# A change to a kernel

A Trainium2 kernel in Tile. Each change is traced through the code before it is run; then its result is given, and at the end why.

## The inputs

From the reference program:

~~~python
D_MODEL = 1024
BATCH = 1
SEQ = 256
DEPTH = 2
CHUNK = 64
HEAD_DIM = 128
EPS = 1e-6
N_HEADS_A = 4
A_WIDTH = N_HEADS_A * HEAD_DIM
IDX_HEADS = 8
IDX_DIM = 64
IDX_TOPK_MAX = 256
N_HEADS_B = 4
GLA_DK = 64
GLA_DV = 128
GLA_GATE_RANK = 16
GLA_TAU = 16.0
B_WIDTH = N_HEADS_B * GLA_DV
N_HEADS_C = 8
C_WIDTH = N_HEADS_C * HEAD_DIM
SB_QBLOCK = 128
ROPE_THETA = 500000.0
ROPE_FRACTION = 4
D_FF = 4 * D_MODEL
N_EVEN = (DEPTH + 1) // 2
N_ODD = DEPTH // 2
AB_SIZES = (
    A_WIDTH, A_WIDTH, A_WIDTH,
    IDX_HEADS * IDX_DIM, IDX_DIM, IDX_HEADS,
    N_HEADS_B * GLA_DK, N_HEADS_B * GLA_DK,
    B_WIDTH,
    GLA_GATE_RANK,
    B_WIDTH,
)
AB_PROJ = sum(AB_SIZES)
DEPTH_2 = 1
N_META = 16
FOURIER_GROUPS = 4
FOURIER_GROUP_DIM = 128
FOURIER_WIDTH = FOURIER_GROUPS * FOURIER_GROUP_DIM
CONV_HEADS = 8
CONV_HEAD_DIM = 64
CONV_WIDTH = CONV_HEADS * CONV_HEAD_DIM
CONV_TAPS = 3
N_BRANCHES = 2
D_FF_2 = 2816
RMS_EPS = 1e-6
_drawn_inputs = setup_inputs
def setup_inputs(seed=0):
    out = dict(first_inputs(seed))
    for name, value in second_inputs(seed + 1).items():
        if name != "x":
            out[name + "_2"] = value
    return out
def setup_inputs(seed=0):
    import zlib
    import numpy as np
    out = dict(_drawn_inputs(seed))
    spreads = {}
    factors = {'gq_a': 8.0,
     'gk_a': 8.0,
     'g_gla': 4.907,
     'gq_c': 8.0,
     'gk_c': 8.0,
     'g_mix_pre_2': 3.952,
     'b_gates_2': 25.782,
     'conv_b_mix_2': 64.0,
     'g_mix_post_2': 6.33,
     'g_ffn_pre_2': 4.785,
     'conv_b_ffn_2': 26.752,
     'g_ffn_post_2': 27.361}
    for name, (base, spread) in spreads.items():
        noise = np.random.default_rng([zlib.crc32(name.encode()), seed]).standard_normal(out[name].shape)
        drawn = base * np.exp(spread * noise) if base else spread * noise
        out[name] = __import__('jax').numpy.asarray(drawn.astype(out[name].dtype))
    for name, factor in factors.items():
        out[name] = (out[name] * factor).astype(out[name].dtype)
    return out
~~~

## The kernel

This version passes the check below. Parts that the changes do not touch are left out, as marked.

~~~python
import math
from contextlib import ExitStack
import numpy as np
import concourse.bass as bass
import concourse.tile as tile
from concourse import mybir
from concourse._compat import with_exitstack
F32 = mybir.dt.float32
F32R = mybir.dt.float32r
I32 = mybir.dt.int32
AF = mybir.ActivationFunctionType
ALU = mybir.AluOpType
PSUM = bass.MemoryType.PSUM
P = 128
D = 1024
T = 256
# ... lines 17 to 21 left out
NU = L2 - T0
# ... lines 23 to 26 left out
NEG = -3.0e38
# ... lines 28 to 47 left out
def _constants():
# ... lines 49 to 79 left out
    for lv in GLA_LEVELS:
        m = (s // (2 * lv) == t // (2 * lv)) & (s % (2 * lv) < lv) & (t % (2 * lv) >= lv)
        m = m.reshape(P, P // (2 * lv), 2, lv)[:, :, 1, :].reshape(P, 64)
        put(f"g{lv}", np.concatenate([m, m], axis=1).astype(np.float32))
# ... lines 84 to 91 left out
    for name, full in (("cl", np.cos(ang)), ("sl", -np.sin(ang))):
# ... lines 93 to 95 left out
        for part, a in enumerate((high, full - high)):
# ... lines 97 to 108 left out
        self.flush, self.need, self.gens, self.before = flush, need, gens, before
        self.after, self.tiles, self.soon, self.w = after, tiles, soon, None
@with_exitstack
def tile_two_blocks(ctx, tc, A, out, upto=None):
    nc = tc.nc
    ctx.enter_context(tc.manual_schedule())
    V, S, PE, G = nc.vector, nc.scalar, nc.tensor, nc.gpsimd
# ... lines 116 to 119 left out
    turns = {"ax": 0, "bx": 0}
    def bank(tag):
        if tag in turns:
            turns[tag] ^= 1
            tag = ("ba" if tag == "ax" else "dc")[turns[tag]]
        return psum.tile([P, 512], F32, name="aux_" + tag, tag="aux_" + tag, bufs=1)
# ... lines 126 to 169 left out
        src = st.sel(st.chunk.t)
# ... lines 171 to 176 left out
    def pre_hi(st, part=slice(None)):
        if st.w is None:
            alloc(st)
        wh, wl, src = st.w
        S.activation(wh[:, part], src[:, part], AF.Copy)
    def pre_lo(st, part=slice(None)):
        wh, wl, src = st.w
        V.tensor_tensor(wl[:, part], src[:, part], wh[:, part].bitcast(F32), op=ALU.subtract)
    def run():
# ... lines 186 to 206 left out
        for j in range(4):
            part = slice(2 * j, 2 * j + 2)
# ... lines 209 to 271 left out
        V.tensor_tensor(dst_l, src, dst_h.bitcast(F32), op=ALU.subtract)
    work = ctx.enter_context(tc.tile_pool(name="work", bufs=1))
    def square(j, src, n):
# ... lines 275 to 277 left out
        sq = work.tile([P, L2], F32, name="sq", tag="sq", bufs=2)
        S.activation(sq[:, :n], src, AF.Square)
        return sq
    def add_square(sq, n):
        if sq is not None:
            G.tensor_tensor(sqacc[:, :n], sqacc[:, :n], sq[:, :n], op=ALU.add)
    def first_squares():
        sq = []
        for m0 in range(0, KT, 2):
            t = box["tmp"]("pexp", 4).rearrange("p (m n) -> p m n", m=2)
            S.activation(t, hx[:, m0:m0 + 2, :], AF.Square)
            sq += [t[:, 0], t[:, 1]]
        yield
        acc = sqacc[:, :T]
        G.tensor_tensor(sq[0], sq[0], sq[1], op=ALU.add)
        G.tensor_tensor(sq[2], sq[2], sq[3], op=ALU.add)
        for j in (5, 6, 7):
            V.tensor_tensor(sq[4], sq[4], sq[j], op=ALU.add)
        V.tensor_tensor(acc, sq[0], sq[2], op=ALU.add)
        V.tensor_tensor(acc, acc, sq[4], op=ALU.add)
    def prep(m0, gname, lo=META, n=T, m=2):
        tiles = [(j, h[:, j, lo:lo + n]) for j in range(m0, m0 + m)]
        for j, src in tiles:
# ... lines 301 to 303 left out
        for j, src in tiles:
            V.scalar_tensor_tensor(xl[:, j, :n], src, pcol(gname, j), xh[:, j, :n].bitcast(F32),
                                   op0=ALU.mult, op1=ALU.subtract)
        for sq in sqs:
            add_square(sq, n)
# ... lines 309 to 313 left out
    def stats(n, natural=False, last=None, place=None):
# ... lines 315 to 319 left out
        if natural:
            for tt in range(2):
                PE.matmul(ps[:, n + tt:n + tt + 1], sqacc[:, tt * P:(tt + 1) * P], ones[:, 0:1],
                          start=False, stop=True, skip_group_check=True)
# ... lines 324 to 330 left out
        V.tensor_tensor(v, v, y, op=ALU.mult)
        V.tensor_tensor(v, v, y, op=ALU.mult)
        V.scalar_tensor_tensor(r, v, 1.5, y, op0=ALU.add, op1=ALU.mult)
        return r
    def head_rstd(ps, w, width, tag, bufs=1):
        r = width.tile([P, 512], F32, name=tag, tag=tag, bufs=bufs)
        S.activation(r[:, :w], ps[:, :w], AF.Ln, scale=1.0 / P, bias=epsc)
        S.activation(r[:, :w], r[:, :w], AF.Exp, scale=-0.5)
        return r
    def mmT(ps, wh, wl, bh, bl, start, stop, skip=False):
        nk = wh.shape[1]
        for j in range(nk):
            a, b = bh(j), bl(j)
            first, last = start and j == 0, stop and j == nk - 1
            PE.matmul(ps, wh[:, j, :], a, start=first, stop=False, skip_group_check=skip)
            PE.matmul(ps, wh[:, j, :], b, start=False, stop=False, skip_group_check=skip)
            PE.matmul(ps, wl[:, j, :], a, start=False, stop=last, skip_group_check=skip)
    def xmov(n):
        return (lambda k: xh[:, k, :n]), (lambda k: xl[:, k, :n])
    X256 = xmov(T)
    def together(gens):
        gens = list(gens)
        while gens:
            for g in list(gens):
                if next(g, "end") == "end":
                    gens.remove(g)
            if gens:
                yield
    def as_gen(f):
        g = f() if f else None
        if g is not None:
            yield from g
    def begin(f=None):
        def before():
            box["tiles"] = 0
            if f:
                f()
        return before
    def first_steps(ch, place, mov, post, before, after, soon=False):
        for q in range(4):
            def mm(wh, wl, q=q):
                for m in range(4):
                    o, first = place(m, q == 0)
                    c = slice(m * P, (m + 1) * P)
                    mmT(o, wh[:, :, c], wl[:, :, c], lambda j: mov[0](2 * q + j), lambda j: mov[1](2 * q + j),
                        q == 0 and first, q == 3, skip=True)
            steps.append(Step(ch, lambda t, q=q: t.rearrange("p (k n) -> p k n", n=512)[:, 2 * q:2 * q + 2, :], mm,
                              **(dict(post=post, flush=True, before=begin(before), after=after) if q == 3
                                 else dict(tiles=2 * q + 2, soon=soon and q == 0))))
    def two(t):
        return t.rearrange("p (m n) -> p m n", m=2)
    def bc(a, m):
        return a[:, None, :].to_broadcast([P, m, a.shape[1]])
    def mstep(ch, col, place, kcnt, mov, **kw):
        def sel(t):
            return t[:, :kcnt[0] * kcnt[1]].rearrange("p (k n) -> p k n", n=kcnt[1])[:, :, col:col + P]
        def mm(wh, wl):
            mmT(place(), wh, wl, mov[0], mov[1], True, True, skip=True)
        steps.append(Step(ch, sel, mm, **kw))
    def mixer_ab():
        w = A["w_ab"]
        es = ExitStack()
        pool = es.enter_context(tc.tile_pool(name="ab", bufs=1))
        cst = pool.tile([P, N_CST1], F32, name="cst")
        def const(name, lo=0, n=None):
            o, wd = _CST[name]
            return cst[:, o + lo:o + lo + (n or wd - lo)]
        wgu = pool.tile([P, 256], F32, name="wgu")
        def tl(name, shape, dt=F32, bufs=1):
            return pool.tile(shape, dt, name=name, tag=name, bufs=bufs)
        sm = tl("sm", [P, T])
        ikt = tl("ikt", [P, T])
        iqa = pool.tile([P, 4, T], F32, name="iqt", tag="iqpt")
        iqt = [iqa[:, 0:2, :], iqa[:, 2:4, :]]
        iwn = tl("iwn", [P, 16])
        qb, kb = tl("qb", [P, 2, T]), tl("kb", [P, 2, T])
        bcum = tl("bcum", [P, 2, T])
        vb, va = tl("vb", [P, 2, 512]), tl("va", [P, 2, 512])
        qa = [tl(f"qa{j}", [P, 2, T]) for j in range(2)]
        ka = [tl(f"ka{j}", [P, 2, T]) for j in range(2)]
        og = [tl(f"og{j}", [P, 2, T]) for j in range(2)]
        oh = tl("oh", [P, 8, T], F32R)
        ol = tl("ol", [P, 8, T], F32R)
        score = [tl("score0", [P, P]), tl("score1", [P, T])]
# ... lines 415 to 420 stand in the diff
            chunks[1].load()
            nc.sync.dma_start(cst[:, :N_CST0], A["cst"][:, :N_CST0])
            nc.sync.dma_start(wgu, A["wgu"])
        def later_loads():
            nc.sync.dma_start(cst[:, N_CST0:], A["cst"][:, N_CST0:N_CST1])
            nc.sync.dma_start(h[:, :, 0:META], A["metaT"])
        box["late_loads"], box["tmp"] = late_loads, tmp
        shufI = [(p + 8 if p < 8 else p - 8 if p < 16 else p) for p in range(32)]
        shufA = [(p + 16) % 32 for p in range(32)]
        def rope(x, sh, mask, name):
            p, m = x.shape[0], x.shape[1]
            def table(nm):
                return const(nm + name)[:p, None, :].to_broadcast([p, m, T])
            V.stream_shuffle(sh, x, mask)
            V.tensor_tensor(x, x, table("cos"), op=ALU.mult)
            V.tensor_tensor(sh, sh, table("sin"), op=ALU.mult)
            V.tensor_tensor(x, x, sh, op=ALU.add)
        c_sm = wchunk(w, 0, 8, C_SM, 128)
        c_iq = [wchunk(w, 0, 8, C_IQ + 256 * j, 256) for j in range(2)]
        at = {"qk": C_QB, "qa": C_QA, "ka": C_KA, "va": C_VA, "vb": C_VB, "og": C_OG}
        b = {}
        def half(key, j):
            def place():
                if j == 0:
                    b[key] = mmbank()
                return b[key][:, j * T:(j + 1) * T]
            return place
        def ev(dst, key, m=2):
            V.tensor_tensor(dst, two(b[key])[:, :m, :], bc(box["r"][:, :T], m), op=ALU.mult)
        def first_mm(wh, wl):
            mmT(half("sm", 0)(), wh, wl, X256[0], X256[1], True, True, skip=True)
        def second():
            box["r"] = stats(T, natural=True)
            box["rate"] = RATE_AB
        def sm_post():
            yield
            ev(sm[:, None, :], "sm", 1)
        steps.append(Step(c_sm, lambda t: t[:, :1024].rearrange("p (k n) -> p k n", n=P), first_mm, sm_post,
                          flush=True, gens=[("a", "ik", lambda: g_ik()), ("d", "gate", lambda: g_gate())]))
        k8 = (8, 512)
        for j in range(4):
            kw = {}
            if j % 2:
                def post(j=j):
                    ev(iqt[j // 2], f"iq{j // 2}")
                kw = dict(post=post)
                if j == 3:
                    kw["gens"] = [("a", "iqr", lambda: g_iq()), ("a", "idx", lambda: g_idx()), ("a", "topk", lambda: g_topk())]
            if j == 0:
                kw["after"] = second
            mstep(c_iq[j // 2], (j % 2) * P, half(f"iq{j // 2}", j % 2), (8, 256), X256, **kw)
        def heads(nm, ch, dsts, gn):
            for j in range(4):
                kw = {}
                if j % 2:
                    def post(j=j):
                        ev(dsts[j // 2], f"{nm}{j // 2}")
                    kw = dict(post=post, gens=[("bc"[j // 2], f"{nm}n{j // 2}", lambda j=j: g_qkn(dsts[j // 2], gn, j // 2))])
                    if nm == "ka" and j == 3:
                        kw["gens"] += [("b", "rope", lambda: g_rope()), ("b", "dsa", lambda: g_dsa())]
                mstep(ch, j * P, half(f"{nm}{j // 2}", j % 2), k8, X256, **kw)
        def qkb(ch):
            for j in range(4):
                kw = {}
                if j % 2:
                    def post(j=j):
                        if j == 1:
                            V.scalar_tensor_tensor(qb, two(b["qk0"]), 0.125, bc(box["r"][:, :T], 2),
                                                   op0=ALU.mult, op1=ALU.mult)
                        else:
                            ev(kb, "qk1")
                    kw = dict(post=post)
                    if j == 3:
                        kw["gens"] = [("d", "gla", lambda: g_gla()), ("d", "glao", lambda: g_glao())]
                mstep(ch, j * P, half(f"qk{j // 2}", j % 2), k8, X256, **kw)
        def natural(ch, dst, key):
            for q in range(4):
                def mm(wh, wl, q=q):
                    if q == 0:
                        b[key] = [mmbank(), mmbank()]
# ... lines 501 to 508 left out
                def post():
                    for tt in range(2):
                        S.activation(dst[:, tt, :], b[key][tt], AF.Copy, scale=box["r"][:, T + tt:T + tt + 1])
# ... lines 512 to 522 left out
        for i, nm in enumerate(ORDER):
# ... lines 524 to 528 left out
                heads("qa", ch, qa, "gq_a")
            elif nm == "ka":
                heads("ka", ch, ka, "gk_a")
            elif nm == "og":
                gates(ch)
            else:
                natural(ch, {"va": va, "vb": vb}[nm], nm)
            if i == 0:
                steps[n0].before = later_loads
        def g_ik():
            rope(sm[0:32, None, :], tmp("hr", 1)[0:32, None, :T], shufI, "I")
            yield 1.4
            x = bank("ax")
            PE.matmul(x[:, :T], const("dup"), sm, start=True, stop=True)
            for tt in range(2):
                PE.matmul(x[:, T + 8 * tt:T + 8 * tt + 8], sm[:, tt * P:(tt + 1) * P], const("sel"),
                          start=False, stop=True, skip_group_check=True)
            yield
            S.activation(ikt, x[:, :T], AF.Copy)
            V.tensor_scalar(iwn, x[:, T:T + 16], 0.125 * 8 ** -0.5, None, op0=ALU.mult)
            yield 0.1
        def g_iq():
            pk = two(tmp("ropes", 1))
            rows = [(pk[64 * (c % 2) + 32 * e:64 * (c % 2) + 32 * e + 32, c // 2], iqa[64 * e:64 * e + 32, c])
                    for c in range(4) for e in range(2)]
            for dst, src in rows:
                S.activation(dst, src, AF.Copy)
            yield
            rope(pk, two(tmp("hr", 1)), shufI, "I")
            yield 2.4
            for src, dst in rows:
                S.activation(dst, src, AF.Copy)
            yield
        def g_idx():
            def logits(rnd):
                bk = [bank("ax"), bank("ax")]
                n, q0 = (T, P) if rnd < 2 else (P, 0)
                for c in range(512 // n):
                    for e in range(2):
                        src = iqt[rnd][:, c] if rnd < 2 else iqt[c // 2][:, c % 2]
                        PE.matmul(bk[e][:, c * n:(c + 1) * n], src[64 * e:64 * e + 64, q0:q0 + P],
                                  ikt[64 * e:64 * e + 64, 0:n], start=c == 0, stop=True, skip_group_check=True)
                return bk
            def relu(bk):
                rl = []
                for e in range(2):
                    r = tmp("pexp", 4)
                    S.activation(r, bk[e], AF.Relu)
                    rl.append(r)
                return rl
            def gather(rnd, rl):
                n, x = (T, 1) if rnd < 2 else (P, 0)
                for c in range(512 // n):
                    for e in range(2):
                        hd = 2 * c + e + (4 if rnd == 1 else 0)
                        src, wt = rl[e][:, c * n:(c + 1) * n], iwn[:, 8 * x + hd:8 * x + hd + 1]
                        if hd == 0:
                            V.tensor_scalar(score[x], src, wt, None, op0=ALU.mult)
                        else:
                            V.scalar_tensor_tensor(score[x], src, wt, score[x], op0=ALU.mult, op1=ALU.add)
                        yield
            b0 = logits(0)
            yield
            r0 = relu(b0)
            b1 = logits(1)
            yield
            for _ in gather(0, r0):
                pass
            r1 = relu(b1)
            b2 = logits(2)
            yield 1.7
            r2 = relu(b2)
            sums = [gather(2, r2), gather(1, r1)]
            for _ in range(4):
                next(sums[0])
                next(sums[1])
            yield 2.7
            for _ in sums[0]:
                pass
            yield 1.5
# ... lines 609 to 626 stand in the diff
            S.activation(two(sq), q, AF.Square)
            yield
            ps = mmbank()
            PE.matmul(ps, ones, sq, start=True, stop=True)
            r = head_rstd(ps, 512, pool, "ropes" if odd else "hr")
            yield
            V.scalar_tensor_tensor(q, q, pcol(gn), two(r), op0=ALU.mult, op1=ALU.mult)
            yield 0.6
        def g_rope():
            while not {"qan0", "qan1", "kan0", "kan1"} <= done:
                yield
            both = ((qa, tmp("qb_t", 1)), (ka, tmp("qc_t", 1)))
            for qs, pk in both:
                for hd in range(4):
                    S.activation(pk[32 * hd:32 * hd + 32, :T], qs[hd // 2][0:32, hd % 2, :], AF.Copy)
            yield
            for qs, pk in both:
                rope(pk[:, None, :T], pk[:, None, T:], shufA, "A")
                yield 1.4
            for qs, pk in both:
                for hd in range(4):
                    S.activation(qs[hd // 2][0:32, hd % 2, :], pk[32 * hd:32 * hd + 32, :T], AF.Copy)
            yield
        def g_dsa():
            while "topk" not in done:
                yield
            pt = pool.tile([P, 4, 3, P], F32, name="pt", tag="iqpt")
            sc = P ** -0.5
            def chain(rnd):
                ps = bank("ax")
                if rnd < 2:
                    for j in range(2):
                        PE.matmul(ps[:, j * T:(j + 1) * T], qa[rnd][:, j, P:], ka[rnd][:, j, :], start=True, stop=True)
                    nh, n, pn = 2, T, pen[1]
                else:
                    for hd in range(4):
                        PE.matmul(ps[:, hd * P:(hd + 1) * P], qa[hd // 2][:, hd % 2, :P], ka[hd // 2][:, hd % 2, :P],
                                  start=True, stop=True)
                    nh, n, pn = 4, P, pen[0]
                yield
                e = tmp("pexp", 4)
                e3 = e.rearrange("p (m n) -> p m n", m=nh)
                mx = pool.tile([P, 16], F32, name="mx", tag="mx", bufs=3)
                for hd in range(nh):
                    V.tensor_tensor_reduce(e3[:, hd, :], ps[:, hd * n:(hd + 1) * n], pn, sc, NEG, ALU.add, ALU.max,
                                           mx[:, hd:hd + 1])
                V.tensor_scalar(mx[:, 4:4 + nh], mx[:, 0:nh], -1.0, None, op0=ALU.mult)
                yield 0.9
                for hd in range(nh):
                    S.activation(e3[:, hd, :], e3[:, hd, :], AF.Exp, bias=mx[:, 4 + hd:5 + hd],
                                 accum_out=mx[:, 8 + hd:9 + hd])
                yield
                V.reciprocal(mx[:, 12:12 + nh], mx[:, 8:8 + nh])
                for hd in range(nh):
                    S.activation(e3[:, hd, :], e3[:, hd, :], AF.Copy, scale=mx[:, 12 + hd:13 + hd])
                yield
                tp = bank("ax")
                for j in range(4):
                    PE.transpose(tp[:, j * P:(j + 1) * P], e[:, j * P:(j + 1) * P], const("ident"))
                yield
                if rnd < 2:
                    S.activation(pt[:, 2 * rnd:2 * rnd + 2, 1:3, :], tp.rearrange("p (h k n) -> p h k n", h=2, k=2), AF.Copy)
                else:
                    S.activation(pt[:, :, 0, :], tp.rearrange("p (m n) -> p m n", n=P), AF.Copy)
                yield
            live, todo = [chain(0), chain(1)], [chain(2)]
            while live:
                for g in list(live):
                    if next(g, "end") == "end":
                        live.remove(g)
                live += todo
                todo = []
                yield 1.0
            while "ev_va" not in done:
                yield
            pss = []
            for pr in range(2):
                ps = bank("ax")
                for j in range(2):
                    hd = 2 * pr + j
                    PE.matmul(ps[:, j * T:(j + 1) * T], va[:, 0, hd * P:(hd + 1) * P], pt[:, hd, 0:2, :],
                              start=j == 0, stop=False, skip_group_check=True)
                    PE.matmul(ps[:, j * T + P:(j + 1) * T], va[:, 1, hd * P:(hd + 1) * P], pt[:, hd, 2, :],
                              start=False, stop=True, skip_group_check=True)
                pss.append(ps)
            yield
            for pr in range(2):
                S.activation(oh[:, 2 * pr:2 * pr + 2, :], two(pss[pr]), AF.Copy)
            yield
            for pr in range(2):
                V.tensor_tensor(ol[:, 2 * pr:2 * pr + 2, :], two(pss[pr]), oh[:, 2 * pr:2 * pr + 2, :].bitcast(F32),
                                op=ALU.subtract)
            yield 1.3
        def g_gate():
            yield
            ps = bank("bx")
            for j in range(2):
                PE.matmul(ps[:, j * T:(j + 1) * T], wgu[:, j * P:(j + 1) * P], sm, start=j == 0, stop=True,
                          skip_group_check=True)
            yield
            ab, mn = tmp("gd", 2), tmp("gx", 2)
            for j in range(2):
                S.activation(ab[:, j * T:(j + 1) * T], ps[:, j * T:(j + 1) * T], AF.Abs, bias=pcol("b_gate", j))
                V.tensor_scalar(mn[:, j * T:(j + 1) * T], ps[:, j * T:(j + 1) * T], pcol("b_gate", j), 0.0,
                                op0=ALU.add, op1=ALU.min)
            S.activation(ab, ab, AF.Exp, scale=-1.0)
            S.activation(ab, ab, AF.Ln, bias=onec)
            yield 0.7
            V.tensor_tensor(mn, mn, ab, op=ALU.subtract)
            for j in range(2):
                V.tensor_tensor_scan(bcum[:, j, :], onec.to_broadcast([P, T]), mn[:, j * T:(j + 1) * T], 0.0,
                                     op0=ALU.mult, op1=ALU.add)
            yield 1.3
        def g_gla():
            av = attd.rearrange("p (a e) t -> p e a t", e=2)
            def diagonal():
                bk = [bank("bx"), bank("bx")]
                for a in range(2):
                    for blk in range(2):
                        for e in range(2):
                            r = slice(64 * e, 64 * e + 64)
                            PE.matmul(bk[e][:, (2 * a + blk) * P:(2 * a + blk + 1) * P], kb[r, a, blk * P:(blk + 1) * P],
                                      qb[r, a, blk * P:(blk + 1) * P], start=(a == 0 and blk == 0), stop=True,
                                      skip_group_check=True)
                yield
                for e in range(2):
# ... lines 753 to 773 stand in the diff
                            PE.matmul(bk[e][:, a * P:(a + 1) * P], x[r, a, 0:P], x[r, a, P:2 * P], start=a == 0, stop=True,
                                      skip_group_check=True)
                    yield
                    ao = atto.rearrange("p (a e) t -> p e a t", e=2)
# ... lines 778 to 799 stand in the diff
                        live.remove(g)
                if todo:
                    g = todo.pop(0)
                    next(g)
                    live.append(g)
                yield 2.5
        def g_silu(j):
            while "rope" not in done:
                yield
            s = tmp("hr", 1)
            S.activation(two(s), og[j], AF.Exp, scale=-1.0)
            S.activation(s, s, AF.Ln, bias=onec)
            S.activation(s, s, AF.Exp, scale=-1.0)
            yield
            V.tensor_tensor(og[j], og[j], two(s), op=ALU.mult)
            yield 0.6
        def g_glao():
            while not {"ev_vb", "rope"} <= done:
                yield
            pss, sqs, obs, rs = [], [], [], []
            for pr in range(2):
                ps = bank("bx")
                for j in range(2):
                    hd = 2 * pr + j
                    o = ps[:, j * T:(j + 1) * T]
                    PE.matmul(o[:, :P], vb[:, 0, hd * P:(hd + 1) * P], attd[:, hd, 0:P], start=j == 0, stop=True,
                              skip_group_check=True)
                    PE.matmul(o[:, P:], vb[:, 0, hd * P:(hd + 1) * P], atto[:, hd, :], start=False, stop=False,
                              skip_group_check=True)
                    PE.matmul(o[:, P:], vb[:, 1, hd * P:(hd + 1) * P], attd[:, hd, P:], start=False, stop=True,
                              skip_group_check=True)
                pss.append(ps)
            yield
            for pr in range(2):
                sq = tmp("gx", 2)
                S.activation(sq, pss[pr], AF.Square)
                sqs.append(sq)
            yield
            while not {"silu0", "silu1"} <= done:
                yield
            for pr in range(2):
                ob = tmp("gd", 2)
                V.scalar_tensor_tensor(two(ob), two(pss[pr]), pcol("g_gla"), og[pr], op0=ALU.mult, op1=ALU.mult)
                obs.append(ob)
            for pr in range(2):
                ps = bank("bx")
                PE.matmul(ps, ones, sqs[pr], start=True, stop=True)
                rs.append(head_rstd(ps, 512, pool, ("qb_t", "qc_t")[pr]))
            yield 1.3
            for pr in range(2):
                V.tensor_tensor(obs[pr], obs[pr], rs[pr], op=ALU.mult)
                S.activation(oh[:, 4 + 2 * pr:6 + 2 * pr, :], two(obs[pr]), AF.Copy)
            yield 1.3
            for pr in range(2):
                dst = slice(4 + 2 * pr, 6 + 2 * pr)
                V.tensor_tensor(ol[:, dst, :], two(obs[pr]), oh[:, dst, :].bitcast(F32), op=ALU.subtract)
            box["rate"] = 99.0
        out_proj(A["w_out_ab"], (lambda k: oh[:, k, :]), (lambda k: ol[:, k, :]), "g_ffn0",
                 (["dsa"], ["glao"], ()), es)
    def out_proj(w, bh, bl, gname, need, es):
        banks = []
        ch = wchunk(w, 0, 4, 0, 1024)
        for mp in range(4):
            def mm(wh, wl, mp=mp):
                banks.append(mmbank())
                for j in range(2):
                    mmT(banks[mp][:, j * T:(j + 1) * T], wh[:, :, j * P:(j + 1) * P], wl[:, :, j * P:(j + 1) * P],
                        bh, bl, j == 0, False, skip=True)
            steps.append(Step(ch, lambda t, mp=mp: t.rearrange("p (k n) -> p k n", n=1024)[:, :, mp * T:(mp + 1) * T], mm,
                              need=need[0] if mp == 0 else ()))
        ch = wchunk(w, 4, 4, 0, 1024)
        for kp in range(2):
            for half in range(2):
                def mm(wh, wl, kp=kp, half=half):
                    for j in range(4):
                        o = banks[2 * half + j // 2][:, (j % 2) * T:(j % 2 + 1) * T]
                        mmT(o, wh[:, :, j * P:(j + 1) * P], wl[:, :, j * P:(j + 1) * P], lambda k: bh(4 + 2 * kp + k),
                            lambda k: bl(4 + 2 * kp + k), False, kp == 1, skip=True)
                def post(half=half):
                    def one(mp):
                        hp = hx[:, 2 * mp:2 * mp + 2, :]
                        V.tensor_tensor(hp, hp, two(banks[mp]), op=ALU.add)
                        yield
                        yield from prep(2 * mp, gname)
                    first, second = one(2 * half), one(2 * half + 1)
                    next(first)
                    next(first)
                    next(second)
                    yield
                    next(first, None)
                    next(second)
                    yield
                    next(second, None)
                    if half:
                        es.close()
                steps.append(Step(ch, lambda t, kp=kp, half=half: t.rearrange("p (k n) -> p k n", n=1024)
                                  [:, 2 * kp:2 * kp + 2, half * 512:(half + 1) * 512], mm,
                                  post if kp else None, need=need[1 + kp] if half == 0 else ()))
    def mlp(layer, gname, lo, n):
        wu, wd = A["w_up"][layer], A["w_down"][layer]
        st = {}
        def start():
            st["es"] = ExitStack()
            pool = st["es"].enter_context(tc.tile_pool(name=f"mlp{layer}", bufs=1))
            st["hh"] = pool.tile([P, 32, T], F32R, name="hh")
            st["hl"] = pool.tile([P, 32, T], F32R, name="hl")
            st["pool"] = pool
        b = {}
        def place(m, new):
            if new and m % 2 == 0:
                b[m // 2] = mmbank()
            return b[m // 2][:, (m % 2) * T:(m % 2 + 1) * T], m % 2 == 0
        early = []
        for m in range(32):
            if m % 4 == 0:
                ch = wchunk(wu, 0, 8, m * P, 512)
            def mm(wh, wl, m=m):
                if m % 2 == 0:
                    b[m // 2] = mmbank()
                mmT(b[m // 2][:, (m % 2) * T:(m % 2 + 1) * T], wh, wl, X256[0], X256[1], True, True, skip=True)
            def post(m=m):
                u = st["pool"].tile([P, 512], F32, name="u", tag="u", bufs=2)
                V.scalar_tensor_tensor(two(u), two(b[m // 2]), 0.0, bc(box["r"][:, :T], 2), op0=ALU.max, op1=ALU.mult)
                q = st["pool"].tile([P, 512], F32, name="q", tag="q", bufs=2)
                yield
                S.activation(q, u, AF.Square)
                hh, hl = st["hh"][:, m - 1:m + 1, :], st["hl"][:, m - 1:m + 1, :]
                S.activation(hh, two(u), AF.Square)
                yield
                V.tensor_tensor(hl, two(q), hh.bitcast(F32), op=ALU.subtract)
            if m < 3:
                early.append(post)
            elif m == 3:
                first_steps(ch, place, X256, lambda post=post: together([early[1](), post()]), before=start,
                            after=rstd_after(T, place=lambda: bank("d")))
# ... lines 935 to 937 left out
        for mq in range(2):
            for kc in range(4):
                ch = wchunk(wd, 8 * kc, 8, mq * 512, 512)
                for j in range(4):
# ... lines 942 to 949 left out
                    def post(mq=mq, j=j):
# ... lines 951 to 953 left out
                        V.tensor_tensor(hp, hp, two(b[region(mq, j)[0]])[:, :m], op=ALU.add)
# ... lines 955 to 960 left out
    def mixer_c():
# ... lines 962 to 985 left out
        def tmp(name, bufs=2):
            return st["pool"].tile([P, 512], F32, name=name, tag=name, bufs=bufs)
        def tmpr(name):
            return st["pool"].tile([P, 512], F32R, name=name, tag=name, bufs=2)
        def g_head(hd):
            tag = "abcd"[hd % 4]
            qk = b["qk", hd]
            sq, sh, sl = tmp("sq"), tmpr("sh"), tmpr("sl")
            S.activation(sq, qk, AF.Square)
            S.activation(sh, qk, AF.Square)
            V.tensor_tensor(sl, sq, sh.bitcast(F32), op=ALU.subtract)
            yield
            ps = bank(tag)
# ... lines 999 to 1005 left out
            z = bank(tag)
            PE.matmul(z[:, 0:T], qk[:, T:T + P], qk[:, 0:T], start=True, stop=False, skip_group_check=True)
            PE.matmul(z[:, T:T + P], qk[:, T + P:2 * T], qk[:, P:T], start=False, stop=False, skip_group_check=True)
            yield
            n = 3 * P
            e, sp = tmp("e", 4), tmp("sp", 4)
# ... lines 1012 to 1022 left out
            PE.matmul(z[:, 0:n], st["ntrir"], sh[:, :n], start=False, stop=False, skip_group_check=True)
            PE.matmul(z[:, 0:n], st["ntrir"], sl[:, :n], start=False, stop=False, skip_group_check=True)
            PE.matmul(z[:, P:T], st["ncon"], sp[:, T:n], start=False, stop=True, skip_group_check=True)
# ... lines 1026 to 1033 left out
            o = bank(tag)
            v = st[f"v{hd // 4}"]
            c = slice((hd % 4) * P, (hd % 4 + 1) * P)
            PE.matmul(o[:, 0:T], v[:, 0, c], e[:, 0:T], start=True, stop=False, skip_group_check=True)
            PE.matmul(o[:, P:T], v[:, 1, c], e[:, T:n], start=False, stop=True, skip_group_check=True)
# ... lines 1039 to 1064 left out
        def qk_steps(half):
            for hp in range(2):
# ... lines 1067 to 1071 left out
                for j in range(2):
                    hd = 4 * half + 2 * hp + j
                    for i in range(2):
# ... lines 1075 to 1078 left out
                        def post(hd=hd):
                            b["qk", hd] = tmp("qk", 5)
                            V.tensor_tensor(two(b["qk", hd]), two(b["ps", hd]), bc(box["r"][:, :T], 2), op=ALU.mult)
# ... lines 1082 to 1095 left out
    def block2_mix():
# ... lines 1097 to 1118 left out
        def tmp(name, bufs=2):
            return st["pool"].tile([P, 512], F32, name=name, tag=name, bufs=bufs)
# ... lines 1121 to 1129 left out
        def g_fourier(g):
# ... lines 1131 to 1136 left out
            ps = bank("ax")
            for i, x in enumerate((u, uo)):
                for j in range(2):
                    n = P if j == 0 else NF - P
                    PE.matmul(ps[:n, (2 * j + i) * P:(2 * j + i + 1) * P], x[:, j * P:j * P + n], cc("ccsc", i * P, P),
                              start=i == 0 and j == 0, stop=True, skip_group_check=True)
# ... lines 1143 to 1150 left out
            ps = bank("ax")
            for j in range(2):
                n = P if j == 0 else NF - P
                for i, nm in enumerate(("cl", "sl")):
                    c = slice((2 * j + i) * P, (2 * j + i + 1) * P)
# ... lines 1156 to 1172 left out
        def vb_post(m, ps):
            j = m - 12
            ci = st["ci"][:, j, :]
            t = tmp("vt", 4)[:, :NU]
# ... lines 1177 to 1184 left out
        def bg_post(m, ps):
            j = m - 8
            t = tmp("vt", 4)[:, :NU]
# ... lines 1188 to 1193 left out
        def gate_post(m, ps):
            j = m - 16
            t = tmp("vt", 4)[:, :NU]
# ... lines 1197 to 1201 left out
        for nm, m0, post in order:
            ch = wchunk(w, 0, 8, m0 * P, 512)
            if nm == "u":
                def place(m, new):
                    if new:
                        b["cur", m] = mmbank() if m == 0 else bank("ax") if m < 3 else bank("c")
                    return b["cur", m][:, :L2], True
                first_steps(ch, place, movf, lambda: together(as_gen(lambda m=m: u_post(m, b["cur", m])) for m in range(4)),
                            before=start, after=rstd_after(L2, place=lambda: bank("d")))
# ... lines 1211 to 1214 left out
        for mq in range(2):
# ... lines 1216 to 1219 left out
            for j in range(4):
# ... lines 1221 to 1226 left out
                def post(m=m):
                    ya, yb = b["m", m]
                    t, t2 = tmp("vt", 4)[:, :NU], tmp("vt2", 2)[:, :NU]
# ... lines 1230 to 1238 left out
        for mq in range(2):
            ch = wchunk(A["w_out_2"], 0, 8, mq * 512, 512)
            for j in range(4):
# ... lines 1242 to 1245 left out
                def post(m=m):
# ... lines 1247 to 1250 left out
                    sq = square(m, ps, NU)
                    S.activation(st["mg"][:, m, :], ps, AF.Copy, scale=pcol("g_mix_post", m))
                    if m < 7:
                        yield
                        add_square(sq, NU)
                    else:
                        r = stats(NU, last=sq)
# ... lines 1258 to 1265 left out
    def block2_ffn():
# ... lines 1267 to 1279 left out
        for jp in range(NF2 // 2):
# ... lines 1281 to 1320 left out
            if jp == 0:
                def place(m, new):
                    if new:
                        b[m % 2, m // 2] = mmbank() if m == 0 else bank("abc"[m - 1])
                    return b[m % 2, m // 2][:, :NU], True
                first_steps(ch, place, mov, lambda early=early: together([g() for g in early]), before=start,
                            after=rstd_after(NU, place=lambda: bank("d")), soon=True)
        kcs = [(0, 8), (8, 8), (16, 6)]
        for mq in range(2):
            for ki, (k0, kn) in enumerate(kcs):
                ch = wchunk(wd, k0, kn, mq * 512, 512)
                for j in range(4):
# ... lines 1333 to 1340 left out
                    def post(mq=mq, j=j):
# ... lines 1342 to 1350 left out
                        if m0 < 7:
                            yield
                            for sq in sqs:
                                add_square(sq, T)
# ... lines 1355 to 1364 left out
    parts = [("ab", mixer_ab), ("mlp0", lambda: mlp(0, "g_mix1", META, T)), ("c", mixer_c),
# ... lines 1366 to 1375 left out
def _pack(inputs):
# ... lines 1377 to 1393 left out
    for name, n in (("qa", 512), ("ka", 512), ("va", 512), ("iq", 512), ("ik", 64), ("iw", 8), ("qb", 256),
                    ("kb", 256), ("vb", 512), ("gl", 16), ("og", 512)):
# ... lines 1396 to 1399 left out
    a["w_ab"] = np.concatenate([sm] + [parts[k] for k in ("iq", "qb", "kb", "vb", "qa", "ka", "va", "og")], axis=1)
# ... lines 1401 to 1421 left out
~~~

## The check

Each version is built for the chip and then run in the instruction-level simulator with its race detector on. The run must end, and the outputs must be finite and agree with the reference within bounds. A version can fail by a data race, a semaphore race, a deadlock, NaN or inf, wrong values, a read of memory that it has not written, or a refusal by the build. The simulator fills memory that was never written with NaN and refuses most reads of bytes that still belong to an earlier tile. Tile gives a tile its slot at its first write; tiles of one tag take their slots in the order in which the code first writes them, while other ready work may be reordered; a deadlock over slots is found when the kernel is built.

## Change 1, to the kernel above

~~~diff
--- before.py
+++ after.py
@@ -415,6 +415,9 @@
         pen = [tl("pen0", [P, P]), tl("pen1", [P, T])]
         attd = tl("attd", [P, 4, T])
         atto = tl("atto", [P, 4, P])
+        xqs = [tl(f"xq{i}", [P, 2, 2, 2, 64]) for i in range(2)]
+        for t in xqs:
+            V.memset(t, 0.0)
         def tmp(name, bufs):
             return pool.tile([P, 512], F32, name=name, tag=name, bufs=bufs)
         def late_loads():
@@ -609,18 +612,17 @@
         def g_topk():
             V.memset(score[1][0:64, 192:256], NEG)
             V.memset(score[0][0:64, 64:128], NEG)
-            wks = [tmp("qa_t", 2)[:, :P], tmp("qa_t", 2)[:, :T]]
             for r in range(8):
-                src = score if r == 0 else wks
+                src = score if r == 0 else pen
                 m8 = [pool.tile([P, 8], F32, name="m8", tag="m8", bufs=4) for _ in range(2)]
                 for x in (1, 0):
                     V.max(m8[x], src[x])
                 for x in (1, 0):
-                    V.match_replace(wks[x], m8[x], src[x], NEG)
+                    V.match_replace(pen[x], m8[x], src[x], NEG)
                 if r % 2:
                     yield 2.1
             for x in (1, 0):
-                V.tensor_tensor(pen[x], wks[x], score[x], op=ALU.is_equal)
+                V.tensor_tensor(pen[x], pen[x], score[x], op=ALU.is_equal)
                 G.tensor_scalar(pen[x], pen[x], -BIG, None, op0=ALU.mult)
         def g_qkn(q, gn, odd):
             sq = tmp("qc_t" if odd else "qb_t", 1)
@@ -753,21 +755,29 @@
                     V.tensor_tensor(av[:, e].rearrange("p a (k t) -> p a k t", t=P),
                                     bk[e].rearrange("p (a k t) -> p a k t", a=2, k=2),
                                     const("ident")[:, None, None, :].to_broadcast([P, 2, 2, P]), op=ALU.mult)
-            def level(lv):
+            def level(i, lv):
                 def v(x):
                     return x.rearrange("p h (n w l) -> p (h n) w l", w=2, l=lv)
                 d, x = two(tmp("gd", 2)), two(tmp("gx", 2))
                 n = T // (2 * lv)
+                xq = xqs[i % 2]
                 ref = v(bcum)[:, :, 0, lv - 1:lv].to_broadcast([P, 2 * n, lv])
                 V.tensor_tensor(v(d)[:, :, 0, :], ref, v(bcum)[:, :, 0, :], op=ALU.subtract)
                 V.tensor_tensor(v(d)[:, :, 1, :], v(bcum)[:, :, 1, :], ref, op=ALU.subtract)
                 S.activation(d, d, AF.Exp, scale=1.0 / 16.0)
                 yield
                 V.tensor_tensor(v(x)[:, :, 0, :], v(d)[:, :, 0, :], v(kb)[:, :, 0, :], op=ALU.mult)
-                V.tensor_tensor(v(x)[:, :, 1, :], v(d)[:, :, 1, :], v(qb)[:, :, 1, :], op=ALU.mult)
-                yield
-                bk = [bank("bx"), bank("bx")]
                 if lv == 128:
+                    V.tensor_tensor(v(x)[:, :, 1, :], v(d)[:, :, 1, :], v(qb)[:, :, 1, :], op=ALU.mult)
+                else:
+                    for e in range(2):
+                        r = slice(64 * e, 64 * e + 64)
+                        V.tensor_tensor(xq[r, :, :, e, :].rearrange("p a b (n l) -> p (a b) n l", l=lv),
+                                        v(d)[r].rearrange("p (c n) w l -> p c n w l", c=4)[:, :, :, 1, :],
+                                        v(qb)[r].rearrange("p (c n) w l -> p c n w l", c=4)[:, :, :, 1, :], op=ALU.mult)
+                yield
+                if lv == 128:
+                    bk = [bank("bx"), bank("bx")]
                     for a in range(2):
                         for e in range(2):
                             r = slice(64 * e, 64 * e + 64)
@@ -778,22 +788,20 @@
                     for e in range(2):
                         S.activation(ao[:, e], bk[e][:, :2 * P].rearrange("p (a t) -> p a t", a=2), AF.Copy)
                 else:
-                    xr = x.rearrange("p h (n w l) -> p h n w l", w=2, l=lv)
-                    nb = n // 2
+                    bk = bank("bx")
+                    o = bk.rearrange("p (e c t) -> p e c t", e=2, c=4)
                     for a in range(2):
                         for blk in range(2):
-                            for e in range(2):
-                                r = slice(64 * e, 64 * e + 64)
-                                PE.matmul(bk[e][:, (2 * a + blk) * 64:(2 * a + blk + 1) * 64], x[r, a, blk * P:(blk + 1) * P],
-                                          xr[r, a, blk * nb:(blk + 1) * nb, 1, :],
-                                          start=(a == 0 and blk == 0), stop=True, skip_group_check=True)
+                            c = 2 * a + blk
+                            PE.matmul(o[:, :, c, :], x[:, a, blk * P:(blk + 1) * P], xq[:, a, blk], start=c == 0, stop=True,
+                                      skip_group_check=True)
                     yield
                     mk = const(f"g{lv}").bitcast(I32).rearrange("p (n l) -> p n l", l=lv)[:, None].to_broadcast([P, 2, n, lv])
                     for e in range(2):
                         dst = av[:, e].rearrange("p a (n w l) -> p a n w l", w=2, l=lv)[:, :, :, 1, :]
-                        V.copy_predicated(dst, mk, bk[e][:, :T].rearrange("p (a n l) -> p a n l", a=2, l=lv))
+                        V.copy_predicated(dst, mk, bk[:, e * T:(e + 1) * T].rearrange("p (a n l) -> p a n l", a=2, l=lv))
             live = []
-            todo = [level(128), diagonal()] + [level(lv) for lv in (64, 32, 16, 8, 4, 2, 1)]
+            todo = [level(0, 128), diagonal()] + [level(i, lv) for i, lv in enumerate((64, 32, 16, 8, 4, 2, 1))]
             while live or todo:
                 for g in list(live):
                     if next(g, "end") == "end":
~~~

### Trace

1. The diff, hunk by hunk.
- Hunk 1: two new tiles `xq0`, `xq1` of shape [P,2,2,2,64] fp32 in pool "ab", zeroed by `V.memset` in the body of `mixer_ab`.
- Hunk 2: `g_topk` drops tag "qa_t" (bufs 2) and uses `pen[x]` as the working buffer of `match_replace` and of `is_equal`.
- Hunk 3: `level(i, lv)`; for lv<128 the q side goes to `xq[r,:,:,e,:]` instead of `v(x)[:,:,1,:]`; the two `bank("bx")` calls move under `lv == 128`.
- Hunk 4: for lv<128 one `bank("bx")`, four K=128 matmuls into `o[:, :, c, :]`; `copy_predicated` reads `bk[:, e*T:(e+1)*T]`; `todo` passes `i`.

2. Space. Each `xq` is 512 fp32 = 2048 B per partition, two tiles 4096 B. Tag "qa_t" was 2 × 2048 B = 4096 B and has no other printed user. Net change is zero.

3. When do the memsets run? `mixer_ab` builds `steps` and its tiles are written inside closures later; the memsets are traced when `mixer_ab()` is called. Pool "ab" is already entered on `es` at that line, so the tiles belong to an open pool. Each has its own tag with bufs=1, so it takes a slot at the memset and no other tile competes for it. The memsets have one SBUF output and no input. Both tiles are fully written before any read.

4. `g_topk` in place. Trip r=0: `V.max(m8[x], score[x])`, then `V.match_replace(pen[x], m8[x], score[x], NEG)` writes all of `pen[1]` [P,256] and `pen[0]` [P,128], shapes equal to `score[1]`, `score[0]` and to the old `wks` slices. Trips 1 to 7 read and write `pen[x]`, with output exactly on the input, as `wks` was. After r=7, `is_equal` writes `pen[x]` from `pen[x]` and `score[x]`, element for element. `score` is never overwritten by the loop. `g_dsa` reads `pen` only after `"topk" in done`, so it sees the final mask. Values are unchanged.

5. Shapes of the new write. `d` is [P,2,256]; `v(d)` is [P, 2n, 2, lv] with n = 256/(2lv). `"p (c n) w l -> p c n w l", c=4` gives c = 2h + blk and inner count n/2 = 64/lv. For lv=64: (h n) has 4 entries, inner 1, operand [64,4,1,64]. For lv=8: 32 entries, inner 8, [64,4,8,8]. For lv=1: 256 entries, inner 64, [64,4,64,1]. The destination `xq[r,:,:,e,:]` is [64,2,2,64] with steps a=256, b=128; (a b) merges since 256 = 2·128, giving [64,4,64/lv,lv]. Shapes agree and c = 2a + b on both sides. All three operands start on partition 64e, so both SBUF inputs share a quadrant; three free dims each.

6. Is `x` read where it is no longer written? For lv<128 only `v(x)[:,:,0,:]` is written: columns with t mod 2lv < lv. The matmul's stationary operand is `x[:, a, blk * P:(blk + 1) * P]`, all 128 columns, including the w=1 halves. For lv=64, a=0, blk=0: columns 0..63 written, columns 64..127 not. In the old code `V.tensor_tensor(v(x)[:, :, 1, :], ...)` ran for every level and filled them; it now stands under `if lv == 128`. No other line writes `x`.

7. Who held those bytes? `x` is `tmp("gx", 2)`, a new tile on each `level` call. Tag "gx" in first-write order: `mn` in `g_gate` (slot 0, fully written), `x` of level 128 (slot 1, fully written), `x` of level 64 (slot 0), level 32 (slot 1), and on. `diagonal` takes no "gx" tile. So level 64's `x` sits on the slot last held by `mn`; its columns 64..127, 192..255 and the same in h=1 still hold `mn`'s bytes. The simulator refuses most reads of bytes that belong to an earlier tile. The first matmul of level 64, c=0, reads columns 64..127 of h=0. The mask `g{lv}` keeps only rows with `s % (2 * lv) < lv`, so those stale columns feed output rows that `copy_predicated` discards, and the values would be right; the refusal applies to the read itself, before masking. This read happens on every schedule.

8. Remaining arithmetic, had the read been allowed. The moving operand `xq[:, a, blk]` is [128,2,64]: for e=0, rows 0..63 hold q and rows 64..127 hold zero; for e=1 the reverse. The writes touch only `xq[r,...,e,:]` with r matching e, so the zero blocks persist through all levels. Contraction over 128 partitions then equals the old 64-row product per head. Output `o[:, :, c, :]` is columns e·256 + c·64 .. +63, 128 columns, inside one bank. The copy reads `bk[:, e*256:(e+1)*256]` as (a n l) with a step 128, matching c = 2a + blk, blk·64.

9. Accumulation bits. `start=c == 0` clears the whole bank over all four quadrants, since M=128; the Trainium skill, "PSUM — Partial Sum Buffer", states that a matmul without the first flag overwrites where the bit is clear and that a strided output sets bits only on its own columns. c=1..3 use disjoint columns and overwrite. All 512 columns are written before the copy. With full K=128 there is no row tiling, so the one-bank conflict between row tiles does not arise.

10. Reuse of `xq`. Levels 64,16,4,1 use `xq0`, levels 32,8,2 use `xq1`. Level 64 starts in round k, writes `xq0` in round k+1, its matmuls are traced in k+2. Level 16 starts in k+2 and writes in k+3, after those matmuls are traced; Tile tracks that write-after-read. Banks: "bx" alternates d, c with one call per level; each level copies out in k+3 before the level two later, listed after it in `live`, allocates the same tag in k+4. No slot cycle forms.

11. Build legality. The matmul output with two free dims and fp32 K=128 operands stay within 512 columns and one bank; the DVE operands are SBUF with at most one PSUM input in the copy. No rule from the printed lines is broken at build.

12. Weighing. One fault is found and it is certain on every schedule: the stationary read of `x` covers w=1 columns that the change stopped writing, and those bytes still belong to `mn` or an earlier level's `x` in tag "gx". The build should succeed, and the run should stop at level 64's first matmul with a refused read of another tile's data.

Verdict before the run: it reads memory that it has not written, or goes out of bounds (chance of passing: 6 in 100).

### Result

The version read memory that it had not written, or went out of bounds.

~~~text
RuntimeError: Attempt to read data for sbuf tensor gx_1145 (id: 162) accessed memory that's potentially conflicting with
  - gx_356 (line 422, id: 72)
~~~

## Trying a fix

Steps 6 and 7 found this fault: `gx_1145` is the `x` of a level below 128, `gx_356` likely `mn`, and line 422 the `pool.tile` of `tmp`. The repair must write every column the stationary slice reads, finitely; one full-width product keeps the four matmuls.

~~~diff
--- before.py
+++ after.py
@@ -767,5 +767,5 @@
                 S.activation(d, d, AF.Exp, scale=1.0 / 16.0)
                 yield
-                V.tensor_tensor(v(x)[:, :, 0, :], v(d)[:, :, 0, :], v(kb)[:, :, 0, :], op=ALU.mult)
+                V.tensor_tensor(x, d, kb, op=ALU.mult)
                 if lv == 128:
                     V.tensor_tensor(v(x)[:, :, 1, :], v(d)[:, :, 1, :], v(qb)[:, :, 1, :], op=ALU.mult)
~~~

`x`, `d` and `kb` are all [P, 2, 256], and `d` is fully written, so every byte of `x` now belongs to the current tile. The added columns are finite, and the mask discards their output rows; at level 128 the `qb` product overwrites them. No space or tile is added. What remains is a fault behind this read, such as the single-bank rotation of `bx` or the two-dimensional matmul output; both look sound. Chance of passing: 90 in 100.

The patched version passed the check.

The pass confirms that the full-width product ends the foreign read and that the rest of the change, left as it was, holds in the simulator; the patched version was not run on a chip, and no hunk was tested alone. It cures the fault. It gives up only the half-width `kb` product: below level 128 the output rows of the extra columns are discarded, and at level 128 the w=1 columns are written twice. No other printed place shows this slip.

## Why change 1 failed

The deciding rule is the simulator's, given under the check and applied in the message: most reads of bytes that still belong to an earlier tile are refused, this matmul's stationary operand included, whatever is done with the result. Before the change, the unconditional `V.tensor_tensor(v(x)[:, :, 1, :], ...)` filled the w=1 columns of each level's `x` before its matmuls loaded them.

By the code only the checker objects: a stationary column feeds only its own output partition, and mask `g{lv}` needs `s % (2 * lv) < lv`, so `copy_predicated` never takes those rows (not run on a chip).

The trace in hindsight. Steps 6 and 7 decided it. The result confirms a read within tag "gx"; the message does not say which level. Step 3 rested on left-out lines for when `mixer_ab()` is called, step 2 on "qa_t" having no unprinted user, and step 11 on unseen builder rules; the run reaching the simulator shows that the build took the version, which settles step 11 and, of step 2, that the tiles fit. The patched version keeps the in-place `pen`, both `xq` tiles and the single bank per level below 128, so its pass speaks for steps 4, 5, 8, 9 and 10 together, without testing any of them alone.

To carry over. When a write to part of a tile is made conditional or redirected to another tile, list every remaining reader's full access pattern, matmul stationary operands included, and check that each column was written under the current tile, even where a later mask discards the result.
